# A change to a kernel

A Trainium2 kernel in Tile for eight cores. Each change is traced through the code before it is run; then its result is given, and at the end why.

## The inputs

From the reference program:

~~~python
D_MODEL = 1024
BATCH = 1
SEQ = 512
DEPTH = 2
MIX_WIDTH = D_MODEL
CONV_WIDTH = MIX_WIDTH // 2
ATT_WIDTH = MIX_WIDTH - CONV_WIDTH
HEAD_DIM = 64
N_ATT_HEADS = ATT_WIDTH // HEAD_DIM
N_CONV_GROUPS = CONV_WIDTH // HEAD_DIM
CONV_K = 3
N_MEM = 256
N_XHEADS = 4
XHEAD_DIM = D_MODEL // N_XHEADS
D_FF = 2816
Q_BLOCK = 128
EPS = 1e-6
IN_COLS = 3 * CONV_WIDTH + 3 * ATT_WIDTH + N_ATT_HEADS
SPLITS = [CONV_WIDTH, 2 * CONV_WIDTH, 3 * CONV_WIDTH,
          3 * CONV_WIDTH + ATT_WIDTH, 3 * CONV_WIDTH + 2 * ATT_WIDTH,
          3 * CONV_WIDTH + 3 * ATT_WIDTH]
N_A_LAYERS = DEPTH // 2
N_B_LAYERS = DEPTH - N_A_LAYERS
QB = 128
DA_HEAD_DIM = 64
DA_HEADS = D_MODEL // (2 * DA_HEAD_DIM)
DA_QK = DA_HEADS * 2 * DA_HEAD_DIM
DA_V = DA_HEADS * 2 * DA_HEAD_DIM
DA_IN = 2 * DA_QK + DA_V + DA_V
LAMBDA_INIT = tuple(0.8 - 0.6 * math.exp(-0.3 * l) for l in range(N_A_LAYERS))
SB_HEAD_DIM = 64
SB_HEADS = D_MODEL // SB_HEAD_DIM
SB_W = SB_HEADS * SB_HEAD_DIM
def setup_float32(seed=0):
    out = dict(first_inputs(seed))
    for name, value in second_inputs(seed + 1).items():
        if name != "x":
            out[name + "_2"] = value
    return out
def setup_float32(seed=0):
    import zlib
    import numpy as np
    out = dict(_drawn_inputs(seed))
    spreads = {}
    factors = {'g_xattn': 4.27,
     'a_norm_2': 3.448,
     'a_q_norm_2': 8.0,
     'a_k_norm_2': 6.895,
     'a_lq1_2': 3.239,
     'a_subln_2': 5.957,
     'kv_norm_2': 7.131,
     'b_norm_2': 7.203}
    for name, (base, spread) in spreads.items():
        noise = np.random.default_rng([zlib.crc32(name.encode()), seed]).standard_normal(out[name].shape)
        drawn = base * np.exp(spread * noise) if base else spread * noise
        out[name] = __import__('jax').numpy.asarray(drawn.astype(out[name].dtype))
    for name, factor in factors.items():
        out[name] = (out[name] * factor).astype(out[name].dtype)
    return out
def setup_inputs():
    return {k: jnp.asarray(v).astype(jnp.bfloat16) for k, v in setup_float32(0).items()}
~~~

## The kernel

This version passes the check below. Parts that the changes do not touch are left out, as marked.

~~~python
import heapq
import math
import numpy as np
import concourse.bass as bass
import concourse.tile as tile
from concourse import mybir
F32 = mybir.dt.float32
BF = mybir.dt.bfloat16
HF = mybir.dt.float16
ACT = mybir.ActivationFunctionType
ALU = mybir.AluOpType
AX = mybir.AxisListType
GROUPS = [list(range(8))]
ALLAX = ("core_a", "core_b", "hbm")
RB = 256
NB = 2
EPS = 1e-6
# ... lines 18 to 23 stand in the diff
    c3 = (None, None, ALLAX)
    return {
        "x": c3,
        "g_ffn1": v2, "g_mix": v2, "g_xattn": v2, "g_ffn2": v2,
# ... lines 28 to 31 left out
        "w_xq": (None, None, ("core_a", "core_b")),
    }
def _aliases():
    A = {"dgm0": ("y0", 1)}
# ... lines 36 to 42 stand in the diff
ALIASES = _aliases()
class Event:
    def __init__(self, n=1):
        self.n, self.t, self.waiters = n, 0, []
# ... lines 47 to 52 stand in the diff
        self.prev = eng
        self.clk[eng] = start + dur
        self.t = start + dur + hop
    def push(self, t, gen, parent, prio):
        heapq.heappush(self.heap, (t, prio, self.seq, gen, parent))
        self.seq += 1
    def set(self, ev):
        ev.n -= 1
        ev.t = max(ev.t, self.t)
        if ev.n == 0:
            for one in ev.waiters:
                self.push(ev.t, *one)
            ev.waiters = []
    def run(self):
        while self.heap:
# ... lines 68 to 71 left out
            except StopIteration:
                if parent is not None:
                    parent[1] = max(parent[1], self.t)
                    parent[2] -= 1
                    if parent[2] == 0:
                        self.push(parent[1], parent[0], parent[3], prio)
                continue
            t = self.t
            if isinstance(r, Event):
                if r.n <= 0:
                    self.push(max(t, r.t), gen, parent, prio)
                else:
                    r.waiters.append((gen, parent, prio))
            elif isinstance(r, list):
                p = [gen, t, len(r), parent]
                for g in r:
# ... lines 88 to 102 stand in the diff
    for v in ap.shape[1:]:
        n *= v
    return n
class Timed:
    def __init__(self, eng, name, d):
        self.eng, self.name, self.d = eng, name, d
    def __getattr__(self, attr):
# ... lines 110 to 112 left out
        def call(*a, **k):
            aps = [v for v in list(a) + list(k.values()) if hasattr(v, "shape")]
# ... lines 115 to 129 left out
        self.ready = Event()
class K:
    def __init__(self, tc, ins, outs):
        self.d = Driver()
        self.tc, self.nc, self.ins, self.outs = tc, TimedNC(tc.nc, self.d), ins, outs
# ... lines 135 to 137 left out
        self.ev = {}
        self.last_pe = None
        self.wt = {}
        self.pr = [0, 1]
        self.xkv = {}
    def event(self, *key, n=1):
        if key not in self.ev:
            self.ev[key] = Event(n)
        return self.ev[key]
    def set(self, *key, n=1):
        self.d.set(self.event(*key, n=n))
# ... lines 149 to 154 stand in the diff
    def pools(self, es):
        tc = self.tc
        self.c = es.enter_context(tc.sbuf_pool(name="const", bufs=1))
        self.w = es.enter_context(tc.sbuf_pool(name="wts", bufs=1))
# ... lines 159 to 168 stand in the diff
    def scr(self, b, i, off, n, dt=F32):
        size = 2 if dt != F32 else 4
        v = self.te[b][1 + i][:].rearrange("p r f -> p (r f)")
# ... lines 172 to 179 stand in the diff
        half = 8
        inv = np.power(np.float32(500000.0), -np.arange(half, dtype=np.float32) / np.float32(half)).astype(np.float32)
        ang = (np.arange(512, dtype=np.float32)[:, None] * inv[None, :]).astype(np.float32)
        cs = np.stack([np.cos(ang), np.sin(ang)], 1).astype(np.float32)
        cs = cs.reshape(4, 128, 2, 8).transpose(1, 0, 2, 3).reshape(128, 64)
        self.tab_d = nc.inline_tensor(np.ascontiguousarray(np.concatenate([(1 - tri) * NEG, (1 - stri) * NEG, cs], 1).astype(np.float32)), name="ctab")
        eye_d = nc.inline_tensor(eye, name="eyetab")
        self.id32 = c.tile([128, 128], F32, name="id32")
        nc.scalar.dma_start(out=self.id32[:], in_=eye_d[:])
        g1 = c.tile([128, 2], BF, name="g1")
        nc.scalar.dma_start(out=g1[:], in_=ins["g_ffn1"][:, :].rearrange("l p -> p l"))
        self.idb = c.tile([128, 128], BF, name="idb")
        self.idh = c.tile([128, 128], HF, name="idh")
# ... lines 193 to 203 left out
        self.svr = c.tile([128, 4, 128], HF, name="svr")
# ... lines 205 to 227 left out
    def gains(self):
        nc, c, ins = self.nc, self.c, self.ins
# ... lines 230 to 239 left out
        for n in ["a_norm_2", "b_norm_2"]:
            nc.sync.dma_start(out=gb[:, col:col + 1], in_=ins[n][:, :].rearrange("l p -> p l"))
            self.gi[n] = col
            col += 1
        nc.sync.dma_start(out=gb[0:64, col:col + 2], in_=ins["g_att_out"][:, :].rearrange("l p -> p l"))
        nc.sync.dma_start(out=gb[64:128, col:col + 2], in_=ins["g_conv_out"][:, :].rearrange("l p -> p l"))
        self.gi["g_y"] = col
        self.ncol = col + 2
        self.cwb = c.tile([128, 2, 3], BF, name="cwb")
        nc.sync.dma_start(out=self.cwb[64:128], in_=ins["w_conv"][:, :, :].rearrange("l k p -> p l k"))
        self.bfb = c.tile([1, 2], BF, name="bfb")
        nc.sync.dma_start(out=self.bfb[:], in_=ins["b_f"][:, :].rearrange("l o -> o l"))
# ... lines 252 to 258 stand in the diff
    def gains_cast(self):
        nc, c = self.nc, self.c
        nc.vector.tensor_copy(self.gv[:, 2:self.ncol], self.gb[:, 2:self.ncol])
        self.gfa = c.tile([128, 1], F32, name="gfa")
# ... lines 263 to 269 left out
        nc.vector.tensor_copy(self.idh[:], self.id32[:])
        nc.vector.tensor_copy(self.mb[:], self.tab[:, 0:128])
        nc.vector.tensor_copy(self.mbs[:], self.tab[:, 128:256])
    def da_consts(self):
# ... lines 274 to 280 stand in the diff
        nc.vector.tensor_copy(row[:, 128:192], r[:, 64:128])
        nc.vector.tensor_copy(row[:, 192:256], r[:, 64:128])
        nc.vector.tensor_scalar_mul(row[:, 256:384], r[:, 384:512], 0.5 * (1.0 - LI))
        nc.vector.tensor_mul(r[:, 0:64], r[:, 128:192], r[:, 192:256])
        nc.vector.tensor_mul(r[:, 64:128], r[:, 256:320], r[:, 320:384])
        sm = c.tile([1, 2], F32, name="lsm")
        nc.vector.tensor_reduce(sm[:], r[:, 0:128].rearrange("p (a b) -> p a b", a=2), axis=AX.X, op=ALU.add)
        nc.scalar.activation(sm[:], sm[:], ACT.Exp)
        nc.vector.scalar_tensor_tensor(row[:, 384:385], sm[:, 0:1], LI, sm[:, 1:2], op0=ALU.add, op1=ALU.subtract)
        yield PE
        ps = self.ps([128, 400])
        self.mm(ps[:], self.ones[0:1, :], row, True, True)
        self.dac = c.tile([128, 400], F32, name="dac")
        nc.vector.tensor_copy(self.dac[:], ps[:])
# ... lines 295 to 297 left out
    def buffers(self):
        g = self.g
        self.eh = [g.tile([128, 8, RB // 2], F32, name="eh%d" % b) for b in range(NB)]
        self.el = [g.tile([128, 8, RB // 2 + 4], F32, name="el%d" % b) for b in range(NB)]
        self.te = [[g.tile([128, 8, RB + 4], F32, name="te%d%d" % (b, k)) for k in range(3)] for b in range(NB)]
        self.tm = [[g.tile([128, RB], F32, name="tm%d%d" % (b, k)) for k in range(3)] for b in range(NB)]
# ... lines 304 to 310 stand in the diff
    def allgather(self, out_ap, in_ap, pattern="R p f -> S p R f"):
        cc = self.cc
        r = cc.sems[self.nsem]
        self.nsem += 1
        inc = cc.remote_dma_broadcast_einops(out_ap, in_ap, remote_sem=r, repeat=pattern)
        cc.wait_inc(r, inc, acquire=[out_ap])
        d = self.d
        size = _free(in_ap) * (4 if in_ap.dtype == F32 else 2) * 1024
        d.clk["pool"] = max(d.t, d.clk["pool"]) + 50
        d.clk["dma"] = max(d.clk["pool"] + 260, d.clk["dma"]) + size * 2.9 / 1048.576
        return (d.clk["dma"] + 400,)
    def square(self, src, tag, scale=1.0):
        sq = self.st([128, RB], F32, tag)
        self.nc.scalar.activation(sq[:], src, ACT.Square, scale=scale)
        return sq
    def rstd(self, ms, k, tag, eps=False):
        rs = self.st([128, k], F32, "rs" + tag, 2)
# ... lines 328 to 331 left out
    def send_norm(self, b, gs, mode, final=False):
        print("EST", b, round(self.d.t), flush=True)
        return (yield from self.send_norm2(b, gs, mode, final))
    def send_norm2(self, b, gs, mode, final=False):
# ... lines 336 to 339 left out
        halves, arr = [], []
# ... lines 341 to 359 left out
        for i, sq in enumerate(sqs):
# ... lines 361 to 387 left out
    def bcast(self, dg, b, tag="rb"):
        ps = self.ps([128, RB], tag="sm", bufs=2)
        self.mm(ps[:], self.ones[:], dg[:].rearrange("p a b -> p (a b)"), True, True)
        rb = self.st([128, RB], F32, tag + str(b), 1)
# ... lines 392 to 399 left out
    def gate(self, dma):
        if self.last_pe is not None and self.d.t > 5000:
            self.tc.add_manual_dep(dma.ins, self.last_pe.ins.name, mybir.DependencyInfo(mybir.DependencyClass.Sync, mybir.DependencyReason.DATA), reason="weight pacing")
# ... lines 403 to 409 left out
        for i, (key, t0, fn) in enumerate(items):
# ... lines 411 to 440 left out
    def ld_wi(self, key):
        wi = self.w.tile([128, 8, 4, 128], BF, tag="gu", name="wi", bufs=2)
# ... lines 443 to 470 left out
        for dst, off in ((0, 1536), (64, 512), (128, 2048), (192, 1024), (320, 0), (384, 2560)):
# ... lines 472 to 489 left out
    def load_x(self):
        nc, ins = self.nc, self.ins
        for b in range(NB):
            xt = self.xT[b]
            ps = self.ps([128, RB], BF)
            for t in range(2):
                self.tr(ps[:, t * 128:(t + 1) * 128], self.xr[:, 2 * b + t, :], self.idb[:])
            nc.vector.tensor_copy(xt[:], ps[:])
    def ffn(self, n, l, two, b):
        nc = self.nc
        kts = [(128, lambda k, u: gu[:, k, u, 0:256:2]), (128, lambda k, u: gu[:, k, u, 1:256:2]), (96, lambda k, u: gu[:, k, u, 256:352])]
        ph = 2 if two else 1
        dt = BF if two else HF
        ev, arr, nm = yield from self.send_norm(b, [self.G("g_" + n, l)], "hl" if two else "h")
        yield arr[0]
# ... lines 505 to 527 stand in the diff
            if two:
                nc.vector.scalar_tensor_tensor(th[0:m], th[0:m], 0.5, gs[0:m, 1, :], op0=ALU.mult, op1=ALU.mult)
                yield 0
                nc.scalar.copy(tm[0:m, 0, :], th[0:m])
                yield 0
                nc.vector.tensor_sub(tm[0:m, 1, :], th[0:m], tm[0:m, 0, :])
# ... lines 534 to 545 stand in the diff
            yield ta[kt]
            yield PE
            for h in range(ph):
# ... lines 549 to 560 stand in the diff
    def recip(self, den, tag):
        rd = self.st([128, 1], F32, "rd" + tag, 2)
        self.nc.vector.reciprocal(rd[:], den[:])
        return rd
    def mix_att(self, l, b, t, qT, y):
        nc = self.nc
        q = 2 * b + t
        nk = (q + 1) * 128
        u = "%d%d" % (b, t)
        P = self.scr(b, 0, 2048 * t, nk)
        PT = self.scr(b, 0, 4096 + 2048 * t, nk)
        yield PE
# ... lines 573 to 579 stand in the diff
        nc.vector.tensor_scalar_mul(dg[:], self.id32[:], rd[:])
        yield PE
        pt = self.psS()
        for kb in range(q + 1):
            self.mm(pt[:, kb * 128:(kb + 1) * 128], P[:, kb * 128:(kb + 1) * 128], dg[:], True, True)
        nc.scalar.copy(PT, pt[:, 0:nk])
        yield PE
        o = self.ps([64, 128], tag="sm", bufs=2)
        for kb in range(q + 1):
            self.mm(o[:], self.vr[:, kb, :], PT[:, kb * 128:(kb + 1) * 128], kb == 0, kb == q)
        nc.vector.tensor_copy(y[0:64, t * 128:(t + 1) * 128], o[:])
        yield 0
    def mix(self, l, b):
        nc = self.nc
        ev, arr, nm = yield from self.send_norm(b, [self.G("g_mix", l)], "hl")
# ... lines 595 to 597 left out
        kT, ub, negc, cw = self.kT, self.ub, self.negc, self.cw
        c0 = b * RB
        qT = self.mq[b]
        cs = self.st([128, RB], F32, "cs%d" % b)
        bs = self.st([128, RB], F32, "bs%d" % b)
# ... lines 603 to 605 left out
        def forget():
            nc.vector.tensor_scalar(f[:], f[:], self.bf[:, l:l + 1], None, op0=ALU.add)
            a = self.st([1, RB], F32, "fa%d" % b)
            yield 0
            if b == 0:
                nc.scalar.preload_act_table_set("natural_log_exp_and_others")
            nc.scalar.activation(a[:], f[:], ACT.Abs)
            nc.scalar.activation(a[:], a[:], ACT.Exp, scale=-1.0)
            nc.scalar.activation(a[:], a[:], ACT.Ln, bias=1.0)
            yield 0
            nc.vector.scalar_tensor_tensor(f[:], f[:], 0.0, a[:], op0=ALU.min, op1=ALU.subtract)
            if b:
                yield self.event("mixk", l)
            nc.vector.tensor_tensor_scan(negc[:, c0:c0 + RB], self.ones[0:1, 0:1].to_broadcast([1, RB]), f[:],
# ... lines 620 to 626 stand in the diff
                for k in range(8):
                    self.mm(ps[:], wm[:, k, t * 128:(t + 1) * 128], ev[h][:, k, :], k == 0 and h == 0, k == 7 and h == 1)
# ... lines 629 to 653 stand in the diff
        if b == 0:
            self.set("mixk", l)
        self.set("done", ("wm", l), n=2)
        yield 0
        def conv():
            nc.vector.tensor_scalar_mul(y[64:128], ub[64:128, c0:c0 + RB], cw[64:128, l, 0:1])
            nc.vector.scalar_tensor_tensor(y[64:128], ub[64:128, c0 + 1:c0 + 1 + RB], cw[64:128, l, 1:2], y[64:128], op0=ALU.mult, op1=ALU.add)
            nc.vector.scalar_tensor_tensor(y[64:128], ub[64:128, c0 + 2:c0 + 2 + RB], cw[64:128, l, 2:3], y[64:128], op0=ALU.mult, op1=ALU.add)
            nc.vector.tensor_mul(y[64:128], y[64:128], bs[64:128])
            yield 0
        def wrap(t):
            yield from self.mix_att(l, b, t, qT, y)
# ... lines 666 to 669 left out
        sq = self.square(y[:], "sq%d" % b)
# ... lines 671 to 677 left out
        te = self.te[b][0][:]
        arr = self.allgather(te, m[:])
# ... lines 680 to 685 left out
        rs = self.rstd(ss[:], 4, "y%d" % b)
# ... lines 687 to 696 left out
        for gi in range(2):
            rb = self.bcast(dgs[gi], b, "rby%d" % gi)
# ... lines 699 to 701 left out
    def mem(self):
# ... lines 703 to 708 left out
        scr = self.st([128, 1024], F32, "own0")
# ... lines 710 to 725 left out
    def mem_kv(self, l):
# ... lines 727 to 734 left out
        kT = self.st([128, 2, 256], F32, "xkT%d" % l)
# ... lines 736 to 744 left out
        for m in range(2):
            yield PE
            ps = self.ps([128, 256])
            for k in range(8):
                for h in range(2):
                    self.mm(ps[:], mg[h][:, k, m * 128:(m + 1) * 128], wk[:, k, 1, :], k == 0 and h == 0, k == 7 and h == 1)
            nc.vector.tensor_scalar_mul(v[:, m, :], ps[:], self.rsm[:, m:m + 1])
            yield 0
        self.xkv[l] = (kT, v)
        self.set("done", ("wkv", l))
        self.set("xkv", l)
    def xattn(self, l, b):
        nc = self.nc
        u = "x%d" % b
        ev, arr, nm = yield from self.send_norm(b, [self.G("g_xattn", l)], "hl")
        yield arr[0]
        yield self.event("w", ("wq", l))
        yield self.event("xkv", l)
# ... lines 763 to 768 stand in the diff
            for h in range(2):
                for k in range(8):
                    self.mm(ps[:, m, :], wq[:, k, m * 128:(m + 1) * 128], ev[h][:, k, bass.ds(par, 128)], k == 0 and h == 0, k == 7 and h == 1)
                if m == 0 and h == 0:
                    yield arr[1]
                    yield PE
        yield nm.ready
        rbo = self.st([128, 128], F32, "rbo%d" % b)
        nc.vector.tensor_copy(rbo[:], nm.rb[:, bass.ds((self.vpid % 2) * 128, 128)])
# ... lines 778 to 790 stand in the diff
        nc.vector.tensor_scalar_mul(dga[:], self.id32[:], rd[:])
        yield PE
        pt = self.psS()
        for kb in range(2):
            self.mm(pt[:, kb * 128:(kb + 1) * 128], P[:, kb * 128:(kb + 1) * 128], dga[:], True, True)
# ... lines 796 to 798 left out
        for m in range(2):
            for kb in range(2):
                self.mm(o[:, m, :], v[:, kb, m * 128:(m + 1) * 128], PT[:, kb * 128:(kb + 1) * 128], kb == 0, kb == 1)
        m32 = self.st([128, RB + 4], F32, "miney%d" % b)
        mine = m32[:, 0:RB].bitcast(BF).rearrange("p (h m f) -> p h m f", h=2, m=2)
# ... lines 804 to 806 left out
        arr = self.allgather(oe, m32[:, 0:RB])
# ... lines 808 to 810 left out
        oev = oe.bitcast(BF)
        yield PE
        ps = self.ps([128, RB])
        for hd in range(4):
            for m in range(2):
                for h in range(2):
                    self.mm(ps[:].rearrange("p (a f) -> p a f", a=2), wo[:, hd * 2 + m, :], oev[:, 2 * hd:2 * hd + 2, (h * 2 + m) * 128:(h * 2 + m + 1) * 128], hd == 0 and m == 0 and h == 0, hd == 3 and m == 1 and h == 1)
        nc.vector.tensor_add(self.x(b), self.x(b), ps[:])
        self.set("done", ("wo", "xo", l), n=2)
    def diff_att(self, b, t, z, mine):
        nc = self.nc
        q = 2 * b + t
        nk = (q + 1) * 128
# ... lines 824 to 834 stand in the diff
        vr = self.vr[:].rearrange("p a c -> p (a c)").bitcast(HF).rearrange("p (a c) -> p a c", a=4)
        yield 0
        sq = self.st([128, 256], F32, "dsq" + u)
        nc.scalar.activation(sq[:], z[:, 0:256], ACT.Square, scale=0.125)
# ... lines 839 to 841 left out
        nc.vector.tensor_reduce(ss[:], sq[:].rearrange("p (a d) -> p a d", a=4), axis=AX.X, op=ALU.add)
        rs = self.rstd(ss[:], 4, "d" + u, True)
        yield 0
        nc.vector.tensor_mul(z4, z4, rs[:].unsqueeze(2).to_broadcast([128, 4, 64]))
        nc.vector.tensor_mul(z[:, 0:256], z[:, 0:256], self.dac[:, 0:256])
# ... lines 847 to 853 stand in the diff
        nc.vector.tensor_mul(ra[:, 3], t2, cos)
        nc.vector.tensor_sub(t1, ra[:, 0], ra[:, 1])
        nc.vector.tensor_add(t2, ra[:, 2], ra[:, 3])
        nc.scalar.copy(vr[:, q, :], z[:, 256:384])
        yield PE
        tp = self.ps([128, 2, 128])
        for j in range(2):
            self.tr(tp[:, j, :], z[:, j * 128:(j + 1) * 128], self.id32[:])
        qT = self.st([128, 128], F32, "dga" + u)
        nc.scalar.copy(qT[:], tp[:, 0, :])
        nc.vector.tensor_copy(kT[:, q * 128:(q + 1) * 128], tp[:, 1, :])
# ... lines 865 to 872 stand in the diff
            S = self.psS()
            self.mm(S[:, 0:nk], qT[c * 64:c * 64 + 64, :], kT[c * 64:c * 64 + 64, 0:nk], True, False)
# ... lines 875 to 881 stand in the diff
        nc.scalar.activation(Ps[1], Ps[1], ACT.Copy, scale=r1[:])
        yield 0
        A = self.scr(b, t, 4096, nk, HF)
        nc.vector.scalar_tensor_tensor(A, Ps[0], r0[:], Ps[1], op0=ALU.mult, op1=ALU.subtract)
        yield PE
        at = self.psS(HF)
        for kb in range(q + 1):
            self.tr(at[:, kb * 128:(kb + 1) * 128], A[:, kb * 128:(kb + 1) * 128], self.idh[:])
        AT = self.scr(b, t, 5120, nk, HF)
        nc.scalar.copy(AT, at[:, 0:nk])
        yield PE
# ... lines 893 to 908 stand in the diff
        nc = self.nc
        ev, arr, nm = yield from self.send_norm(b, [self.gfa[:]], "hl", final=True)
        m32 = self.st([128, RB + 4], F32, "miney%d" % b)
        mine = m32[:, 0:RB // 2].bitcast(HF)
        r12 = self.st([128, 2], F32, "r12%d" % b)
        scaled, kids = Event(), Event(2)
        def scales():
            yield nm.ready
            r1, ss = nm.rs, nm.ss
# ... lines 918 to 920 left out
            r2 = self.rstd(s2[:], 2, "b%d" % b, True)
            yield 0
            nc.vector.tensor_mul(r12[:], r1[:], r2[:])
# ... lines 924 to 936 stand in the diff
                for k in range(8):
                    self.mm(ps[:], ev[h][:, k, t * 128:(t + 1) * 128], wi[:, k].rearrange("p u c -> p (u c)"), k == 0 and h == 0, k == 7 and h == 1)
# ... lines 939 to 948 stand in the diff
        arr = self.allgather(oe, m32[:, 0:RB // 2])
        oev = oe.bitcast(HF)
        yield arr
        yield self.event("w", ("wo", "diff", 0))
        wo = self.wt["wo", "diff", 0]
        yield PE
        ps = self.ps([128, RB])
        for k in range(8):
            self.mm(ps[:], wo[:, k, :], oev[:, k, :], k == 0, k == 7)
        nc.vector.tensor_add(self.x(b), self.x(b), ps[:])
        self.set("done", ("wo", "diff", 0), n=2)
    def sb_att(self, b, t, hd, qT, th, mine):
        nc = self.nc
        q = 2 * b + t
# ... lines 963 to 974 stand in the diff
        self.mm(S[:, nk - 128:nk], self.idb[:], self.mbs[:], False, True)
        nc.scalar.activation(nb[:, 0:nk], S[:, 0:nk], ACT.Sigmoid, scale=-1.0)
        yield 0
        nc.vector.memset(nb[:, nk:nk + 1], 1.0)
        nc.vector.tensor_tensor_scan(nb[:, 0:nk][:, ::-1], nb[:, 0:nk][:, ::-1], self.zero[:, 0:1].to_broadcast([128, nk]), 1.0, op0=ALU.mult, op1=ALU.add)
        nc.vector.tensor_sub(A, nb[:, 1:nk + 1], nb[:, 0:nk])
        yield PE
        at = self.psS(HF)
        for kb in range(q + 1):
            self.tr(at[:, kb * 128:(kb + 1) * 128], A[:, kb * 128:(kb + 1) * 128], self.idh[:])
        nc.scalar.copy(AT, at[:, 0:nk])
        yield PE
        o = self.ps([128, 128], tag="sm", bufs=2)
        for kb in range(q + 1):
            self.mm(o[lo:hi, :], svr[:, kb, lo:hi], AT[:, kb * 128:(kb + 1) * 128], kb == 0, kb == q)
        nc.vector.scalar_tensor_tensor(mine[lo:hi, t * 128:(t + 1) * 128], o[lo:hi, :], 0.5, th[lo:hi, t * 128:(t + 1) * 128], op0=ALU.mult, op1=ALU.mult)
        yield 0
    def sb(self, b):
        nc = self.nc
        ev, arr, nm = yield from self.send_norm(b, [self.G("kv_norm_2"), self.G("b_norm_2")], "hh")
        yield arr[0]
        yield self.event("w", ("gu", "sb", 0))
        wi = self.wt["gu", "sb", 0]
# ... lines 998 to 1024 stand in the diff
        if b == 0:
            self.set("sbk")
        else:
            yield self.event("sbk")
        self.set("done", ("gu", "sb", 0), n=2)
        m32 = self.st([128, RB + 4], F32, "miney%d" % b)
        mine = m32[:, 0:RB // 2].bitcast(HF)
        yield [self.sb_att(b, t, hd, qT, th, mine) for t in range(2) for hd in range(2)]
        oe = self.te[b][0][:, :, 0:RB // 2]
        arr = self.allgather(oe, m32[:, 0:RB // 2])
        oev = oe.bitcast(HF)
        yield arr
        yield self.event("w", ("wo", "sb", 0))
        wo = self.wt["wo", "sb", 0]
        fin = self.st([128, 2, 128], BF, "fin%d" % b)
# ... lines 1040 to 1064 left out
        self.pr[b] = PRIO[b]
# ... lines 1066 to 1068 left out
    def build(self):
        d = self.d
        G = [("gu", "ffn1", 0), ("gu", "ffn2", 0), ("gu", "ffn1", 1), ("gu", "ffn2", 1), ("gu", "diff", 0), ("gu", "sb", 0)]
# ... lines 1072 to 1096 left out
~~~

## The check

Each version is built for the chip and then run in the instruction-level simulator with its race detector on. The run must end, and the outputs must be finite and agree with the reference within bounds. A version can fail by a data race, a semaphore race, a deadlock, NaN or inf, wrong values, a read of memory that it has not written, or a refusal by the build. The simulator fills memory that was never written with NaN and refuses most reads of bytes that still belong to an earlier tile. Tile gives a tile its slot at its first write; tiles of one tag take their slots in the order in which the code first writes them, while other ready work may be reordered; a deadlock over slots is found when the kernel is built.

## Change 1, to the kernel above

~~~diff
--- before.py
+++ after.py
@@ -18,6 +18,7 @@
 LI = 0.8 - 0.6 * math.exp(0.0)
 NEG = -30000.0
 PE = "pe"
+BANK = "bank"
 PRIO = (1, 1)
 def input_shard_spec():
     v2 = (None, ALLAX)
@@ -36,7 +37,7 @@
     for b in "01":
         A.update({k + b: (t + b, n) for k, t, n in (
             ("dg0", "dg", 1), ("dg1", "mqT", 1), ("rby0", "rb", 1), ("rby1", "bs", 1), ("tmp", "cs", 1), ("xqT", "y", 1),
-            ("sqb", "cs", 1), ("f", "sq", 1), ("fa", "th", 2), ("fin", "miney", 1))})
+            ("sqb", "cs", 1), ("f", "sq", 1), ("fa", "th", 3), ("fin", "miney", 1))})
         A.update({"dsq%s0" % b: ("bs" + b, 1), "dsq%s1" % b: ("mqT" + b, 1)})
         A["rbo" + b] = ("dga%s1" % b, 1)
     return A
@@ -47,6 +48,7 @@
 class Driver:
     def __init__(self):
         self.heap, self.seq, self.t, self.prev = [], 0, 0, None
+        self.banks, self.bank_waiters = 4, []
         self.clk = {"pe": 0, "dve": 0, "act": 0, "pool": 0, "dma": 0}
     def op(self, eng, dur, hop=180):
         start = max(self.t - (120 if eng == self.prev else 0), self.clk[eng])
@@ -88,15 +90,27 @@
                     self.push(t, g, p, prio)
             elif isinstance(r, tuple):
                 self.push(max(t, r[0]), gen, parent, prio)
+            elif r is BANK:
+                if self.banks:
+                    self.banks -= 1
+                    self.push(t, gen, parent, prio)
+                else:
+                    self.bank_waiters.append((gen, parent, prio))
             elif isinstance(r, str) and r != PE:
                 self.push(t, gen, parent, int(r))
             elif r is PE:
                 self.push(t, self.at_pe(gen), parent, prio)
             else:
                 self.push(t + r, gen, parent, prio)
+    def release(self):
+        if self.bank_waiters:
+            self.bank_waiters.sort(key=lambda w: w[2])
+            self.push(self.t, *self.bank_waiters.pop(0))
+        else:
+            self.banks += 1
     def at_pe(self, gen):
         while self.clk["pe"] > self.t + 50:
-            yield (self.clk["pe"] - 40,)
+            yield (self.clk["pe"] + 5,)
         yield from gen
 def _free(ap):
     n = 1
@@ -149,6 +163,9 @@
     def mm(self, out, lhsT, rhs, start, stop):
         self.d.op("pe", max(_free(rhs) * 0.52 * (2 if rhs.dtype == F32 else 1), 35), 0 if not stop else 250)
         self.last_pe = self.nc.tensor.matmul(out, lhsT, rhs, start=start, stop=stop)
+    def spawn(self, gen, b):
+        self.d.push(self.d.t, gen, None, self.pr[b])
+        self.d.t = self.d.clk["pe"]
     def tr(self, out, in_, ident):
         self.d.op("pe", 70)
         self.last_pe = self.nc.tensor.transpose(out, in_, ident)
@@ -159,10 +176,10 @@
         self.s = es.enter_context(tc.sbuf_pool(name="work", bufs=1))
         self.g = es.enter_context(tc.sbuf_pool(name="gath", bufs=1))
         self.p = es.enter_context(tc.psum_pool(name="ps", bufs=1))
-    def ps(self, shape, dt=F32, tag="mm", bufs=3):
+    def ps(self, shape, dt=F32, tag="mm", bufs=6):
         return self.p.tile(shape, dt, tag=tag, name=tag, bufs=bufs)
     def psS(self, dt=F32):
-        return self.p.tile([128, 512], dt, tag="S", name="S", bufs=3)
+        return self.p.tile([128, 512], dt, tag="mm", name="mm", bufs=6)
     def st(self, shape, dt, tag, bufs=1):
         tag, bufs = ALIASES.get(tag, (tag, bufs))
         return self.s.tile(shape, dt, tag=tag, name=tag, bufs=bufs)
@@ -172,8 +189,8 @@
         return v[:, off // 4:(off + n * size + 3) // 4].bitcast(dt)[:, 0:n]
     def consts(self):
         nc, c, ins = self.nc, self.c, self.ins
-        self.xr = c.tile([128, 4, 128], BF, name="xr")
-        nc.sync.dma_start(out=self.xr[:], in_=ins["x"][0].rearrange("(t p) f -> p t f", p=128))
+        self.xr = self.vr[:].rearrange("p a c -> p (a c)").bitcast(BF).rearrange("p (a c) -> p a c", a=4)
+        nc.sync.dma_start(out=self.xr, in_=ins["x"][0].rearrange("(t p) f -> p t f", p=128))
         eye = np.eye(128, dtype=np.float32)
         tri = np.tril(np.ones((128, 128), np.float32))
         stri = np.tril(np.ones((128, 128), np.float32), -1)
@@ -252,7 +269,7 @@
         self.gmb = c.tile([128, 2, 8], BF, name="gmb")
         for l in range(2):
             nc.sync.dma_start(out=self.gmb[:, l, :], in_=ins["g_mem"][l, :].rearrange("(k p) -> p k", p=128))
-        self.drow = c.tile([1, 512], BF, name="drow")
+        self.drow = self.svr[0:1].rearrange("p a c -> p (a c)").bitcast(BF)
         for i, n in enumerate(["a_q_norm_2", "a_k_norm_2", "a_lq1_2", "a_lk1_2", "a_lq2_2", "a_lk2_2"]):
             nc.sync.dma_start(out=self.drow[:, i * 64:(i + 1) * 64], in_=ins[n][:, :])
         nc.sync.dma_start(out=self.drow[:, 384:512], in_=ins["a_subln_2"][:, :])
@@ -274,7 +291,7 @@
         nc, c = self.nc, self.c
         r = self.kT[0:1, :]
         row = self.ub[0:1, 0:400]
-        nc.vector.tensor_copy(r, self.drow[:])
+        nc.vector.tensor_copy(r, self.drow)
         nc.vector.memset(row, 0.0)
         nc.vector.tensor_scalar_mul(row[:, 0:64], r[:, 0:64], 0.125)
         nc.vector.tensor_scalar_mul(row[:, 64:128], r[:, 0:64], 0.125)
@@ -304,7 +321,7 @@
         self.kT = g.tile([128, 512], F32, name="kT")
         self.vr = g.tile([128, 4, 64], F32, name="vr")
         self.ub = g.tile([128, 2 + 512], F32, name="ub")
-        self.negc = g.tile([1, 512], F32, name="negc")
+        self.negc = self.ub[0:1, 0:512]
         self.nsem = 0
     def all_buffers(self):
         return [t[:] for t in self.eh + self.el + [t for ts in self.te for t in ts]]
@@ -505,23 +522,13 @@
         yield self.event("w", ("gu", n, l))
         gu = self.wt["gu", n, l]
         tv, ta = [], []
-        for kt, (m, wf) in enumerate(kts):
-            tm32 = self.tm[b][kt][:, 0:ph * RB // 2]
-            tm = tm32.bitcast(dt).rearrange("p (h f) -> p h f", h=ph)
-            yield PE
-            ps = self.ps([128, 2, RB])
-            for u in range(2):
-                for h in range(ph):
-                    for k in range(8):
-                        self.mm(ps[0:m, u, :], wf(k, u), ev[h][:, k, :], k == 0 and h == 0, k == 7 and h == ph - 1)
-                    if two and not (u and h):
-                        yield arr[h if kt == 0 else 0]
-                        yield PE
+        def evac(kt, m, ps, tm32, tm):
             yield nm.ready
             rb = nm.rb
-            gs = self.st([128, 2, RB], F32, "gs%d" % b, 2)
+            gs = self.st([128, 2, RB], F32, "gs%d" % b, 3)
             nc.vector.tensor_mul(gs[0:m], ps[0:m], rb[0:m].unsqueeze(1).to_broadcast([m, 2, RB]))
-            th = self.st([128, RB], F32, "th%d" % b, 2)
+            self.d.release()
+            th = self.st([128, RB], F32, "th%d" % b, 3)
             nc.scalar.activation(th[0:m], gs[0:m, 0, :], ACT.Tanh, scale=0.5)
             yield 0
             nc.vector.scalar_tensor_tensor(th[0:m], th[0:m], 1.0, gs[0:m, 0, :], op0=ALU.add, op1=ALU.mult)
@@ -534,12 +541,31 @@
             else:
                 nc.vector.scalar_tensor_tensor(tm[0:m, 0, :], th[0:m], 0.5, gs[0:m, 1, :], op0=ALU.mult, op1=ALU.mult)
             te = self.te[b][kt][:, :, 0:ph * RB // 2]
-            ta.append(self.allgather(te, tm32))
-            tv.append(te.bitcast(dt))
+            arrival = self.allgather(te, tm32)
+            tv[kt] = te.bitcast(dt)
+            yield arrival
+            self.d.set(ta[kt])
+        for kt, (m, wf) in enumerate(kts):
+            tm32 = self.tm[b][kt][:, 0:ph * RB // 2]
+            tm = tm32.bitcast(dt).rearrange("p (h f) -> p h f", h=ph)
+            yield BANK
+            yield PE
+            ps = self.ps([128, 2, RB])
+            for u in range(2):
+                for h in range(ph):
+                    for k in range(8):
+                        self.mm(ps[0:m, u, :], wf(k, u), ev[h][:, k, :], k == 0 and h == 0, k == 7 and h == ph - 1)
+                    if two and not (u and h):
+                        yield arr[h if kt == 0 else 0]
+                        yield PE
+            ta.append(Event())
+            tv.append(None)
+            self.spawn(evac(kt, m, ps, tm32, tm), b)
         self.set("done", ("gu", n, l), n=2)
         yield ta[0]
         yield self.event("w", ("dn", n, l))
         dn = self.wt["dn", n, l]
+        yield BANK
         ps = self.ps([128, RB])
         for kt in range(3):
             m = kts[kt][0]
@@ -549,12 +575,12 @@
                 for r in range(8):
                     self.mm(ps[:], dn[0:m, r, kt, :], tv[kt][0:m, r, h * RB:(h + 1) * RB], r == 0 and kt == 0 and h == 0, r == 7 and kt == 2 and h == ph - 1)
         nc.vector.scalar_tensor_tensor(self.x(b), ps[:], 0.5, self.x(b), op0=ALU.mult, op1=ALU.add)
+        self.d.release()
         self.set("done", ("dn", n, l), n=2)
     def softmax(self, S, nk, tag, P):
         nc = self.nc
         nm = self.st([128, 1], F32, "nm" + tag, 2)
         nc.vector.tensor_reduce(nm[:], S, axis=AX.X, op=ALU.max, negate=True)
-        yield 0
         den = self.st([128, 1], F32, "den" + tag, 2)
         nc.scalar.activation(P, S, ACT.Exp, bias=nm[:], accum_out=den[:])
         return den
@@ -573,7 +599,7 @@
         S = self.psS()
         self.mm(S[:, 0:nk], qT[:, t * 128:(t + 1) * 128], self.kT[0:65, 0:nk], True, False)
         self.mm(S[:, nk - 128:nk], self.idb[:], self.mb[:], False, True)
-        den = yield from self.softmax(S[:, 0:nk], nk, u, P)
+        den = self.softmax(S[:, 0:nk], nk, u, P)
         yield 0
         rd = self.recip(den, u)
         dg = self.st([128, 128], F32, "dga" + u)
@@ -620,7 +646,28 @@
                                          0.0 if b == 0 else negc[:, c0 - 1:c0], op0=ALU.mult, op1=ALU.subtract)
             nc.vector.tensor_copy(kT[64:65, c0:c0 + RB], negc[:, c0:c0 + RB])
             self.d.set(fready)
+        zev, zps, zdone = [Event(), Event(), Event()], [None] * 3, Event()
+        def evac():
+            for t in (2, 0, 1):
+                yield zev[t]
+                yield nm.ready
+                rb, ps = nm.rb, zps[t]
+                if t == 0:
+                    nc.vector.scalar_tensor_tensor(qT[0:64, :], ps[0:64, :], 0.125, rb[0:64, :], op0=ALU.mult, op1=ALU.mult)
+                    nc.vector.tensor_mul(cs[64:128], ps[64:128, :], rb[64:128, :])
+                elif t == 1:
+                    nc.vector.tensor_mul(kT[0:64, c0:c0 + RB], ps[0:64, :], rb[0:64, :])
+                    nc.vector.tensor_mul(cs[64:128], ps[64:128, :], cs[64:128])
+                    nc.vector.tensor_mul(ub[64:128, 2 + c0:2 + c0 + RB], cs[64:128], rb[64:128, :])
+                else:
+                    nc.vector.tensor_mul(f[:], ps[0:1, :], rb[0:1, :])
+                    self.d.push(self.d.t, forget(), None, self.pr[b])
+                    nc.vector.tensor_mul(bs[64:128], ps[64:128, :], rb[64:128, :])
+                self.d.release()
+            self.d.set(zdone)
+        self.spawn(evac(), b)
         for t in (2, 0, 1):
+            yield BANK
             yield PE
             ps = self.ps([128, RB])
             for h in range(2):
@@ -629,25 +676,17 @@
                 if t == 2 and h == 0:
                     yield arr[1]
                     yield PE
-            yield nm.ready
-            rb, rs = nm.rb, nm.rs
-            if t == 0:
-                nc.vector.scalar_tensor_tensor(qT[0:64, :], ps[0:64, :], 0.125, rb[0:64, :], op0=ALU.mult, op1=ALU.mult)
-                nc.vector.tensor_mul(cs[64:128], ps[64:128, :], rb[64:128, :])
-            elif t == 1:
-                nc.vector.tensor_mul(kT[0:64, c0:c0 + RB], ps[0:64, :], rb[0:64, :])
-                nc.vector.tensor_mul(cs[64:128], ps[64:128, :], cs[64:128])
-                nc.vector.tensor_mul(ub[64:128, 2 + c0:2 + c0 + RB], cs[64:128], rb[64:128, :])
-            else:
-                nc.vector.tensor_mul(f[:], ps[0:1, :], rb[0:1, :])
-                self.d.push(self.d.t, forget(), None, self.pr[b])
-                nc.vector.tensor_mul(bs[64:128], ps[64:128, :], rb[64:128, :])
+            zps[t] = ps
+            self.d.set(zev[t])
+            self.d.t = self.d.clk["pe"]
         yield PE
         ps = self.ps([128, 2, 64], tag="sm", bufs=2)
         for t in range(2):
             for h in range(2):
                 for k in range(8):
                     self.mm(ps[:, t, :], ev[h][:, k, t * 128:(t + 1) * 128], wm[:, k, 384:448], k == 0 and h == 0, k == 7 and h == 1)
+        yield zdone
+        rs = nm.rs
         for t in range(2):
             nc.vector.tensor_scalar_mul(self.vr[:, 2 * b + t, :], ps[:, t, :], rs[:, t:t + 1])
         yield fready
@@ -763,6 +802,7 @@
         wq = self.wt["wq", l]
         kT, v = self.xkv[l]
         par = (self.ppid % 2) * 128
+        yield BANK
         yield PE
         ps = self.ps([128, 2, 128])
         for m in range(2):
@@ -778,13 +818,14 @@
         self.set("done", ("wq", l), n=2)
         qT = self.st([128, 2, 128], F32, "xqT%d" % b)
         nc.vector.scalar_tensor_tensor(qT[:], ps[:], 1.0 / 16, rbo[:].unsqueeze(1).to_broadcast([128, 2, 128]), op0=ALU.mult, op1=ALU.mult)
+        self.d.release()
         yield PE
         S = self.psS()
         for m in range(2):
             self.mm(S[:, 0:256], qT[:, m, :], kT[:, m, :], m == 0, m == 1)
         P = self.scr(b, 0, 0, 256)
         PT = self.scr(b, 0, 4096, 256)
-        den = yield from self.softmax(S[:, 0:256], 256, u, P)
+        den = self.softmax(S[:, 0:256], 256, u, P)
         yield 0
         rd = self.recip(den, u)
         dga = self.st([128, 128], F32, "dga%d0" % b)
@@ -824,11 +865,11 @@
         u = "%d%d" % (b, t)
         kT = self.kT
         def gate():
-            th = self.st([128, 128], F32, "dth" + u)
-            nc.scalar.activation(th[:], z[:, 384:512], ACT.Tanh, scale=0.5)
+            th = self.scr(b, t, 6656, 128)
+            nc.scalar.activation(th, z[:, 384:512], ACT.Tanh, scale=0.5)
             yield 0
-            nc.vector.scalar_tensor_tensor(th[:], th[:], 1.0, z[:, 384:512], op0=ALU.add, op1=ALU.mult)
-            nc.vector.tensor_mul(th[:], th[:], self.dac[:, 256:384])
+            nc.vector.scalar_tensor_tensor(th, th, 1.0, z[:, 384:512], op0=ALU.add, op1=ALU.mult)
+            nc.vector.tensor_mul(th, th, self.dac[:, 256:384])
             nonlocal gth
             gth = th
         gth = None
@@ -847,7 +888,7 @@
         t1, t2 = z4[:, :, 0:8], z4[:, :, 8:16]
         cos = self.rope[:, q, 0:1, :].to_broadcast([128, 4, 8])
         sin = self.rope[:, q, 1:2, :].to_broadcast([128, 4, 8])
-        ra = self.st([128, 4, 4, 8], F32, "ra%d" % b)
+        ra = self.scr(b, t, 7168, 128).rearrange("p (i a c) -> p i a c", i=4, a=4)
         nc.vector.tensor_mul(ra[:, 0], t1, cos)
         nc.vector.tensor_mul(ra[:, 1], t2, sin)
         nc.vector.tensor_mul(ra[:, 2], t1, sin)
@@ -865,8 +906,8 @@
         yield 0
         self.set("dk", q)
         self.d.push(self.d.t + 1000, gate(), None, self.pr[b])
-        if q:
-            yield self.event("dk", q - 1)
+        for p in range(q):
+            yield self.event("dk", p)
         Ps, dens = [], []
         for c in range(2):
             yield PE
@@ -875,7 +916,7 @@
             self.mm(S[:, nk - 128:nk], self.idb[:], self.mb[:], False, True)
             P = self.scr(b, t, 2048 * c, nk)
             Ps.append(P)
-            dens.append((yield from self.softmax(S[:, 0:nk], nk, u + str(c), P)))
+            dens.append((self.softmax(S[:, 0:nk], nk, u + str(c), P)))
         yield 0
         r0, r1 = self.recip(dens[0], u + "0"), self.recip(dens[1], u + "1")
         nc.vector.tensor_mul(r1[:], r1[:], self.dac[:, 384:385])
@@ -893,16 +934,16 @@
         o = self.ps([128, 128], tag="sm", bufs=2)
         for kb in range(q + 1):
             self.mm(o[:], AT[:, kb * 128:(kb + 1) * 128], vr[:, kb, :], kb == 0, kb == q)
-        oq = self.st([128, 128], F32, "oq" + u)
+        oq = self.scr(b, t, 6144, 128)
         os_ = self.st([128, 1], F32, "os" + u)
-        nc.scalar.activation(oq[:], o[:], ACT.Square, accum_out=os_[:], scale=128.0 ** -0.5)
-        nc.vector.tensor_mul(oq[:], o[:], gth[:])
+        nc.scalar.activation(oq, o[:], ACT.Square, accum_out=os_[:], scale=128.0 ** -0.5)
+        nc.vector.tensor_mul(oq, o[:], gth)
         ro = self.rstd(os_[:], 1, "o" + u, True)
         yield 0
-        nc.vector.tensor_scalar_mul(oq[:], oq[:], ro[:])
+        nc.vector.tensor_scalar_mul(oq, oq, ro[:])
         yield PE
         ot = self.ps([128, 128], tag="sm", bufs=2)
-        self.tr(ot[:], oq[:], self.id32[:])
+        self.tr(ot[:], oq, self.id32[:])
         nc.vector.tensor_copy(mine[:, t * 128:(t + 1) * 128], ot[:])
         yield 0
     def diff(self, b):
@@ -924,13 +965,18 @@
             self.d.set(scaled)
             nc.vector.scalar_tensor_tensor(self.x(b), self.x(b), self.G("g_final"), nm.rb[:], op0=ALU.mult, op1=ALU.mult)
         self.d.push(self.d.t, scales(), None, self.pr[b])
-        def kid(t, z):
+        def kid(t, ps):
+            yield scaled
+            z = self.st([128, 512], F32, "gs%d" % b, 3)
+            nc.scalar.activation(z[:], ps[:], ACT.Copy, scale=r12[:, t:t + 1])
+            self.d.release()
             yield from self.diff_att(b, t, z, mine)
             self.d.set(kids)
         yield arr[0]
         yield self.event("w", ("gu", "diff", 0))
         wi = self.wt["gu", "diff", 0]
         for t in range(2):
+            yield BANK
             yield PE
             ps = self.ps([128, 512])
             for h in range(2):
@@ -939,10 +985,7 @@
                 if h == 0:
                     yield arr[1]
                     yield PE
-            yield scaled
-            z = self.st([128, 512], F32, "gs%d" % b, 2)
-            nc.scalar.activation(z[:], ps[:], ACT.Copy, scale=r12[:, t:t + 1])
-            self.d.push(self.d.t, kid(t, z), None, self.pr[b])
+            self.spawn(kid(t, ps), b)
         self.set("done", ("gu", "diff", 0), n=2)
         yield kids
         oe = self.te[b][0][:, :, 0:RB // 2]
@@ -963,12 +1006,10 @@
         nk = (q + 1) * 128
         lo, hi = hd * 64, hd * 64 + 64
         skT, svr = self.skT, self.svr
-        i = 4 * hd + 2 * b + t
-        off = (0, 1600, 4800, 0, 0, 1600, 4800, 0)[i]
-        buf, which = ((0, 0), (0, 0), (0, 0), (0, 1), (1, 0), (1, 0), (1, 0), (1, 1))[i]
-        nb = self.scr(buf, which, off, nk + 1)
-        A = self.scr(buf, which, off + 4 * nk + 4, nk, HF)
-        AT = self.scr(buf, which, off + 6 * nk + 4, nk, HF)
+        off = (0, 3200)[t]
+        nb = self.scr(b, hd, off, nk + 1)
+        A = self.scr(b, hd, off + 4 * nk + 4, nk, HF)
+        AT = self.scr(b, hd, off + 6 * nk + 4, nk, HF)
         yield PE
         S = self.psS()
         self.mm(S[:, 0:nk], qT[lo:hi, t * 128:(t + 1) * 128], skT[lo:hi, 0:nk], True, False)
@@ -998,27 +1039,35 @@
         skT, svr = self.skT, self.svr
         qT = self.st([128, RB], HF, "sqT%d" % b)
         gs = self.st([128, RB], F32, "bs%d" % b)
-        for u, h in ((0, 0), (2, 1), (3, 1)):
-            yield arr[h]
-            yield PE
-            ps = self.ps([128, RB])
-            for k in range(8):
-                self.mm(ps[:], wi[:, k, u, :], ev[h][:, k, :], k == 0, k == 7)
+        zdone = Event(3)
+        def evac(u, ps):
             yield nm.ready
-            rb, rs = nm.rb, nm.rs
+            rb = nm.rb
             if u == 0:
                 nc.vector.tensor_mul(skT[:, b * RB:(b + 1) * RB], ps[:], rb[:])
             elif u == 2:
                 nc.vector.scalar_tensor_tensor(qT[:], ps[:], 0.125, rb[:], op0=ALU.mult, op1=ALU.mult)
             else:
                 nc.vector.tensor_mul(gs[:], ps[:], rb[:])
+            self.d.release()
+            self.d.set(zdone)
+        for u, h in ((0, 0), (2, 1), (3, 1)):
+            yield arr[h]
+            yield BANK
+            yield PE
+            ps = self.ps([128, RB])
+            for k in range(8):
+                self.mm(ps[:], wi[:, k, u, :], ev[h][:, k, :], k == 0, k == 7)
+            self.spawn(evac(u, ps), b)
         for t in range(2):
             yield PE
             ps = self.ps([128, 128], tag="sm", bufs=2)
             for k in range(8):
                 self.mm(ps[:], ev[0][:, k, t * 128:(t + 1) * 128], wi[:, k, 1, :], k == 0, k == 7)
-            nc.vector.tensor_scalar_mul(svr[:, 2 * b + t, :], ps[:], rs[:, t:t + 1])
-        th = self.st([128, RB], F32, "th%d" % b, 2)
+            yield nm.ready
+            nc.vector.tensor_scalar_mul(svr[:, 2 * b + t, :], ps[:], nm.rs[:, t:t + 1])
+        yield zdone
+        th = self.st([128, RB], F32, "th%d" % b, 3)
         nc.scalar.activation(th[:], gs[:], ACT.Tanh, scale=0.5)
         nc.vector.scalar_tensor_tensor(th[:], th[:], 1.0, gs[:], op0=ALU.add, op1=ALU.mult)
         yield 0
~~~

### Trace

1. Inventory, in diff order.
 - `BANK` constant; alias `fa` to 3 bufs; driver counter `banks = 4` with waiters, `release`; `at_pe` waits to `clk + 5`.
 - `spawn`; PSUM: `mm` 3 + `S` 3 become one `mm` tag of 6; `sm` stays 2.
 - `xr` moves into `vr`, `drow` into `svr[0:1]`, `negc` into `ub[0:1, 0:512]`.
 - `ffn`: evacuation becomes a spawned generator; `gs`, `th` get 3 bufs; `ta` holds Events.
 - `softmax` loses its yield; three callers change.
 - `mix`, `xattn`, `diff`, `sb`: BANK tokens; in `mix`, `diff` and `sb` also spawned evacuations.
 - `diff_att`: `th`, `ra`, `oq` move into `scr`; it waits for every earlier `dk`.
 - `sb_att`: scratch becomes `scr(b, hd, off)`.

2. PSUM size: 6 + 2 = 8 banks, as 3 + 3 + 2 before. `ps([128, 2, RB])` and the 512-wide F32 tiles are 2048 B, one bank each, as the Trainium skill (PSUM) requires of a matmul output.

3. Can the `mm` tag deadlock? Tiles held across yields: `ffn` gate and down tiles, `mix` t-tiles, `xattn` q-tile, `diff` z-tile, `sb` u-tiles. Each is preceded by `yield BANK`, and each `release` follows the last reader. At most 4 are held. The printed other users (`mix_att`, `sb_att`, `diff_att`, the S and pt tiles of `xattn`, `mem_kv`, `load_x`, `da_consts`, the wo products) write and read between yields; with `softmax` no longer a generator, S is read in the same stretch that writes it. So two slots remain for tiles whose readers are already in program order. The output half of `mix` and the end of `sb` are left out.

4. Can the tokens deadlock? `ffn` takes three tokens in turn; each evacuation waits only for `nm.ready`. Its down tile takes a token and then waits on `ta[1]`, `ta[2]`, whose gate tiles already have theirs. `diff` `kid` waits on `scaled`, set by `scales`, which shows no token. `xattn` waits for `xkv` before its token. A `release` with a waiter hands over the token without incrementing the counter: 4 is conserved.

5. `sm` has two bufs, and two places now hold one while the norm may be unfinished: `mix` writes the v-tile and then does `yield zdone`; `sb` writes the svr tile and then does `yield nm.ready`. The norm's `bcast` itself asks for `sm`. Could both halves hold both slots before either norm is ready? `at_pe` waking at `clk + 5` does let a main generator, resuming at `clk`, pass a waiting bcast.
 In `mix`, b=0 reaches its sm tile only with three tokens taken, and those are freed only after `nm.ready`. That leaves 1 token, so b=1 stops at its second t-tile and cannot reach its own sm tile. `sb` likewise needs three u-tokens first. So before readiness only one sm slot is held and the bcast finds the other. Once b=0's norm is ready, its sm tile drains without needing b=1. What else the norm allocates is in left-out lines. The question closes on 4 - 3 = 1.

6. `ffn` bookkeeping: for kt = 0, 1, 2, `ta.append(Event())` and `tv.append(None)` precede `spawn`. `evac` sets `tv[kt]`, yields the arrival, then sets `ta[kt]`; the consumer yields `ta[kt]` before reading `tv[kt]`. `m, ps, tm32, tm` are arguments, so no late binding. Three evacuations per half use three `gs` and three `th` slots; `tm[b][kt]` are distinct.

7. `mix`: t order 2, 0, 1. `zps[t] = ps` precedes `set(zev[t])`, and `evac` walks the same order, so `cs[64:128]` is written at t=0 before the multiply at t=1. `forget` is pushed after `f` is written. `zdone` follows kT and ub writes, and `rs = nm.rs` is read after it. `mixk` is set after these, so b=1 finds b=0's kT, vr and ub.

8. `negc` in `ub`: the convolution touches partitions 64 to 127, `negc` partition 0. The other user of that row is `da_consts`, which also holds `kT[0:1]`, row 0 of live keys in `mix`. `negc` lives from b=0's scan to b=1's. The call to `da_consts` is left out; its existing use of kT row 0 already demands a place outside a live `mix`. Nothing printed shows a clash.

9. `xr`: `vr` is 4·64·4 = 1024 B per partition, as BF 512 values, 4×128. The first printed vr compute write is in `mix`, after `load_x` has put x into `xT`. `drow`: `svr[0:1]` is 4·128 HF values, viewed as 512 BF; 6·64 + 128 = 512 are written. `svr` receives values only in `sb`, long after `da_consts`. `svr` is allocated in `consts`; the `build` call order is left out.

10. `diff_att` scratch in `te[b][1+t]`, 8·260·4 = 8320 B: P at 0 and 2048 (to 4096 at nk = 512), A 4096 to 5120, AT 5120 to 6144, oq 6144 to 6656, th 6656 to 7168, ra 7168 to 7680. Disjoint and inside. No printed gather targets `te[b][1]` or `[2]` during `diff`; its gather uses `te[b][0]`. `ra` is 128 values, 4·4·8.

11. Is `gth` still set before `tensor_mul(oq, o[:], gth)` now that `softmax` does not yield? The gate is pushed at +1000. The main path still yields PE for c = 1, then 0, 0, PE, PE, after two score matmul groups, two reduces and two Exp on the modelled clocks. For nk = 128, one c costs about matmuls 200 + 250, then reduce and Exp each with a 180 hop, near 1000 or more. The gate's first half pops around the second c, and its tail follows one Tanh on the same act clock, ahead of the reciprocal, A, at, AT and o stages. Larger nk only delays the use. `gth` is an AP from `scr`, so dropping `[:]` is consistent.

12. `sb_att`: size 8·nk + 4. b=0: 1028 at 0, 2052 at 3200. b=1: 3076 ≤ 3200 at 0; 4100 at 3200 ends at 7300 < 8320. The heads use different buffers, and the two t are disjoint; offsets 4nk+4 and 6nk+4 are multiples of 4. `zdone` with count 3 gates `th` and the attention.

13. SBUF: +2·2 KiB `gs`, +2·1 KiB `th` against roughly xr 1, drow 1, negc 2, dth 2, ra 1, oq 2 KiB removed; the total falls.

14. Weighing: no printed access is unordered, unwritten or out of bounds. Riskiest is the sm tile held across `yield nm.ready` or `yield zdone`; the line that closes it is `self.banks, self.bank_waiters = 4, []`, which keeps the second half from its own sm tile. Residual risk is a slot deadlock through left-out norm or output lines. The forecast is a pass.

Verdict before the run: it passes the check (chance of passing: 75 in 100).

### Result

The version passed the check.

## Why change 1 passed

A near version deadlocked:

~~~text
concourse.bass_interp.DeadlockException: Deadlock detected!
Tile gs0_1706 (needed by I-1707, InstTensorTensor from kernel.py::134) is waiting for a slot of tag 'gs0' (without tag= or offset=, a tile's tag is its name) of pool 'work' (bufs=2); all of that tag's slots are held by gs0_1698, gs0_1702.
If the tiles on a line above must be live at the same time, raise bufs= for their tag or give some of them another tag.
Core 0, ins I-1709, InstActivation from kernel.py::134 deadlocked waiting for instruction I-1707, InstTensorTensor from kernel.py::134 to complete in instruction I-1709
[cut]
~~~

From that version to this one (the hunks that bear on the fault; 9 others are left out):

~~~diff
--- before.py
+++ after.py
@@ -38,5 +38,5 @@
         A.update({k + b: (t + b, n) for k, t, n in (
             ("dg0", "dg", 1), ("dg1", "mqT", 1), ("rby0", "rb", 1), ("rby1", "bs", 1), ("tmp", "cs", 1), ("xqT", "y", 1),
-            ("sqb", "cs", 1), ("f", "sq", 1), ("fa", "th", 2), ("fin", "miney", 1))})
+            ("sqb", "cs", 1), ("f", "sq", 1), ("fa", "th", 3), ("fin", "miney", 1))})
         A.update({"dsq%s0" % b: ("bs" + b, 1), "dsq%s1" % b: ("mqT" + b, 1)})
         A["rbo" + b] = ("dga%s1" % b, 1)
@@ -526,8 +526,8 @@
             yield nm.ready
             rb = nm.rb
-            gs = self.st([128, 2, RB], F32, "gs%d" % b, 2)
+            gs = self.st([128, 2, RB], F32, "gs%d" % b, 3)
             nc.vector.tensor_mul(gs[0:m], ps[0:m], rb[0:m].unsqueeze(1).to_broadcast([m, 2, RB]))
             self.d.release()
-            th = self.st([128, RB], F32, "th%d" % b, 2)
+            th = self.st([128, RB], F32, "th%d" % b, 3)
             nc.scalar.activation(th[0:m], gs[0:m, 0, :], ACT.Tanh, scale=0.5)
             yield 0
@@ -968,5 +968,5 @@
         def kid(t, ps):
             yield scaled
-            z = self.st([128, 512], F32, "gs%d" % b, 2)
+            z = self.st([128, 512], F32, "gs%d" % b, 3)
             nc.scalar.activation(z[:], ps[:], ACT.Copy, scale=r12[:, t:t + 1])
             self.d.release()
@@ -1070,5 +1068,5 @@
             nc.vector.tensor_scalar_mul(svr[:, 2 * b + t, :], ps[:], nm.rs[:, t:t + 1])
         yield zdone
-        th = self.st([128, RB], F32, "th%d" % b, 2)
+        th = self.st([128, RB], F32, "th%d" % b, 3)
         nc.scalar.activation(th[:], gs[:], ACT.Tanh, scale=0.5)
         nc.vector.scalar_tensor_tensor(th[:], th[:], 1.0, gs[:], op0=ALU.add, op1=ALU.mult)
~~~

The place most easily broken is the spawned `evac` of `ffn`. Three of them per half may all wait at `yield nm.ready`. When it is set, each runs its `tensor_mul` into `gs` and its Tanh into `th`, then stops at `yield 0`; the later reads of `gs` (`gs[0:m, 0, :]`, `gs[0:m, 1, :]`) come after that. So three `gs` tiles can be written before the first is finished with. `self.st([128, 2, RB], F32, "gs%d" % b, 3)` gives each its own slot.

The near version gave 2. Its message names `gs0_1698` and `gs0_1702` as holders and `gs0_1706`, needed by I-1707, as waiting for a slot, with the activation I-1709 waiting for I-1707. The names step by 4, which fits tile, multiply, tile, Tanh three times in a row with no later read between. The readers that would free `gs0_1698` are likely queued on the vector engine behind I-1707; the message does not name them.

Before the change one generator evacuated inline: kt = 1 took its tile only after every kt = 0 reader was issued, so 2 sufficed. The rule, from code and message: where the readers that would free a slot are queued behind the later writes, a tag needs as many slots as it has tiles live at the same time, written and not yet past their last reader.

On a chip. No chip run of this version is shown, and a pass in the simulator leaves that open.

The trace in hindsight. Step 6 decided it, "three evacuations per half use three `gs` and three `th` slots", but it counted without running the three generators past `nm.ready`, so why 2 would fail is missing. Step 14 put the greatest risk on the sm tile; the near run stopped on `gs0`.

Recounted: 6 + 2 = 8 banks, 4 - 3 = 1 token, 3200 + 4100 = 7300 B, 6 KiB added against 9 removed.

Steps 5, 8 and 9 rest partly on left-out lines; step 11 on estimated clocks. The pass settles, in the simulator, the doubts over the sm slots, the `build` order and `gth` being set in time.

To carry over. When an inline evacuation becomes spawned generators that wait on one event, count the tiles of each tag that are live at the same time, written and not yet past their last reader, and compare that with `bufs` at every use of the tag.
